# A change to a kernel

A Trainium2 kernel in Tile. Each change is traced through the code before it is run; then its result is given, and at the end why.

## The inputs

From the reference program:

~~~python
D_MODEL = 1024
BATCH = 1
SEQ = 1024
DEPTH = 2
N_MIXERS = 2
N_A_LAYERS = (DEPTH + 1) // 2
N_B_LAYERS = DEPTH // 2
HGRN_EXPAND = 128
HGRN_HEADS = D_MODEL // HGRN_EXPAND
HGRN_HEAD_K = HGRN_EXPAND
HGRN_HEAD_V = D_MODEL // HGRN_HEADS
HGRN_CHUNK = 32
CONV_WIDTH = 31
D_FF = 4 * D_MODEL
DEEPNORM_ALPHA = (2.0 * DEPTH) ** 0.25
DEEPNORM_BETA = (8.0 * DEPTH) ** -0.25
LN_EPS = 1e-5
RMS_EPS = 1e-6
GATE_EPS = 1e-6
kernel_name = "hgrn2_conformer_interleaved_deepnorm"
_drawn_inputs = setup_inputs
def setup_inputs(seed: int = 0) -> dict:
    key = jax.random.key(seed)
    ks = jax.random.split(key, 20)
    D, F, K = D_MODEL, D_FF, CONV_WIDTH
    beta = DEEPNORM_BETA
    def nrm(k, shape, scale):
        return jax.random.normal(k, shape, jnp.float32) * scale
    x = nrm(ks[0], (BATCH, SEQ, D), 1.0)
    ln_mix_g = 1.0 + nrm(ks[1], (DEPTH, D), 0.02)
    ln_mix_b = nrm(ks[2], (DEPTH, D), 0.02)
    ln_ffn_g = 1.0 + nrm(ks[3], (DEPTH, D), 0.02)
    ln_ffn_b = nrm(ks[4], (DEPTH, D), 0.02)
    ffn_w1 = nrm(ks[5], (DEPTH, D, F), D ** -0.5 * beta)
    ffn_w2 = nrm(ks[6], (DEPTH, F, D), F ** -0.5 * beta)
    col_scale = jnp.concatenate([jnp.ones((2 * D,), jnp.float32), jnp.full((D,), beta, jnp.float32),
                                 jnp.ones((D,), jnp.float32)])
    a_w_in = nrm(ks[7], (N_A_LAYERS, D, 4 * D), D ** -0.5) * col_scale
    a_lb_logits = nrm(ks[8], (N_A_LAYERS, D), 0.5)
    a_norm_g = 1.0 + nrm(ks[9], (N_A_LAYERS, D), 0.02)
    a_w_out = nrm(ks[10], (N_A_LAYERS, D, D), D ** -0.5 * beta)
    b_w_pw1 = nrm(ks[11], (N_B_LAYERS, D, 2 * D), D ** -0.5)
    b_b_pw1 = nrm(ks[12], (N_B_LAYERS, 2 * D), 0.02)
    b_w_dw = nrm(ks[13], (N_B_LAYERS, K, D), K ** -0.5)
    b_b_dw = nrm(ks[14], (N_B_LAYERS, D), 0.02)
    b_ln_g = 1.0 + nrm(ks[15], (N_B_LAYERS, D), 0.02)
    b_ln_b = nrm(ks[16], (N_B_LAYERS, D), 0.02)
    b_w_pw2 = nrm(ks[17], (N_B_LAYERS, D, D), D ** -0.5 * beta)
    b_b_pw2 = nrm(ks[18], (N_B_LAYERS, D), 0.02)
    return {"x": x, "ln_mix_g": ln_mix_g, "ln_mix_b": ln_mix_b, "ln_ffn_g": ln_ffn_g, "ln_ffn_b": ln_ffn_b,
            "ffn_w1": ffn_w1, "ffn_w2": ffn_w2,
            "a_w_in": a_w_in, "a_lb_logits": a_lb_logits, "a_norm_g": a_norm_g, "a_w_out": a_w_out,
            "b_w_pw1": b_w_pw1, "b_b_pw1": b_b_pw1, "b_w_dw": b_w_dw, "b_b_dw": b_b_dw,
            "b_ln_g": b_ln_g, "b_ln_b": b_ln_b, "b_w_pw2": b_w_pw2, "b_b_pw2": b_b_pw2}
def setup_inputs(seed=0):
    import zlib
    import numpy as np
    out = dict(_drawn_inputs(seed))
    spreads = {}
    factors = {'a_norm_g': 8.0,
     'b_b_pw1': 8.0,
     'b_b_dw': 7.133,
     'b_ln_g': 8.0,
     'b_ln_b': 8.0,
     'b_b_pw2': 4.16}
    for name, (base, spread) in spreads.items():
        noise = np.random.default_rng([zlib.crc32(name.encode()), seed]).standard_normal(out[name].shape)
        drawn = base * np.exp(spread * noise) if base else spread * noise
        out[name] = __import__('jax').numpy.asarray(drawn.astype(out[name].dtype))
    for name, factor in factors.items():
        out[name] = (out[name] * factor).astype(out[name].dtype)
    return out
~~~

## The kernel

This version passes the check below. Parts that the changes do not touch are left out, as marked.

~~~python
from contextlib import ExitStack
import concourse.bass as bass
import concourse.tile as tile
from concourse import mybir
from concourse.masks import make_identity
F32 = mybir.dt.float32
F32R = mybir.dt.float32r
I32 = mybir.dt.int32
AF = mybir.ActivationFunctionType
ALU = mybir.AluOpType
PSUM = bass.MemoryType.PSUM
P = 128
D = 1024
S = 1024
KB = D // P
H = 8
HT = 512
NTB = HT // P
TAPS = 31
PAD = TAPS - 1
NFC = 8
ALPHA = 4.0 ** 0.25
LN_EPS = 1e-5
RMS_EPS = 1e-6
# ... lines 25 to 30 stand in the diff
        self.queue, self.todo = [], []
    def plan(self, aps):
        self.todo.extend(aps)
    def load(self):
        nc = self.nc
        src = self.todo.pop(0)
        raw = self.raw.tile([P, 1024], F32, tag="raw", name="raw")
        nc.sync.dma_start(out=raw, in_=src)
        slot = self.pool.tile([P, 2, 1024], F32R, tag=self.tag, name=self.tag, bufs=self.bufs)
        nc.scalar.copy(out=slot[:, 0, :], in_=raw)
        nc.vector.tensor_tensor(out=slot[:, 1, :], in0=raw, in1=slot[:, 0, :].bitcast(F32), op=ALU.subtract)
        self.queue.append(slot)
    def ahead(self, n):
        while self.todo and len(self.queue) < n:
            self.load()
    def take(self, n=1):
# ... lines 47 to 52 stand in the diff
    xpool = ctx.enter_context(tc.tile_pool(name="xpool", bufs=2))
    ypool = ctx.enter_context(tc.tile_pool(name="ypool", bufs=2))
# ... lines 55 to 62 stand in the diff
        n = len(parts)
        for i, ((lh, ll), (rh, rl)) in enumerate(parts):
# ... lines 65 to 90 stand in the diff
    one = cst.tile([P, 1], F32, name="one")
    nc.gpsimd.memset(one, 1.0)
    def power_m_half(dst, src, n):
        nc.gpsimd.tensor_tensor(out=dst, in0=src, in1=nhalf[:, :n], op=ALU.pow)
    lg = par[:, LB : LB + H]
    sm = cst.tile([P, 4, H], F32, name="sm")
    lb, oml = cst.tile([P, H], F32, name="lb"), cst.tile([P, H], F32, name="oml")
    nc.vector.tensor_tensor(out=sm[:, 0], in0=lg, in1=lg, op=ALU.subtract)
    nc.scalar.activation(sm[:, 1], sm[:, 0], AF.Exp)
    nc.vector.reciprocal(sm[:, 2], sm[:, 1])
    nc.vector.tensor_tensor(out=sm[:, 3], in0=sm[:, 1], in1=sm[:, 2], op=ALU.mult)
    nc.vector.tensor_tensor(out=lb, in0=sm[:, 3], in1=sm[:, 3], op=ALU.subtract)
    nc.vector.tensor_scalar(out=oml, in0=lb, scalar1=-1.0, scalar2=1.0, op0=ALU.mult, op1=ALU.add)
    y = [ypool.tile([P, NTB, D], F32, tag="y", name=f"o{h}") for h in range(2)]
# ... lines 105 to 110 stand in the diff
        for t in qn + kn + at:
            nc.gpsimd.memset(t, 0.0)
        count = {"nk": 0, "at": 0}
        def lr(t, n):
            v = t.rearrange("p (b h n) -> p b h n", h=2, n=n)
            return v[:, :, 0, :], v[:, :, 1, :]
        def last(v, n):
            return v[:, :, n - 1 : n].to_broadcast([P, v.shape[1], n])
# ... lines 119 to 125 stand in the diff
            k = p1.tile([P, HT], F32, tag="k", name="k")
            nc.scalar.activation(k, zf, AF.Sigmoid)
            nc.vector.tensor_scalar(out=k, in0=k, scalar1=oml[:, h : h + 1], scalar2=lb[:, h : h + 1], op0=ALU.mult, op1=ALU.add)
            F = p1.tile([P, HT], F32, tag="F", name="F")
            nc.vector.tensor_scalar(out=F, in0=k, scalar1=GATE_EPS, scalar2=None, op0=ALU.max)
            nc.scalar.activation(k, k, AF.Identity, bias=one, scale=-1.0)
            G = p1.tile([P, HT], F32, tag="G", name="G")
            (f_l, f_r), (g_l, g_r) = lr(F, 1), lr(G, 1)
            nc.scalar.copy(out=g_l, in_=f_r)
            nc.gpsimd.memset(g_r, 1.0)
            mul(f_r, f_r, f_l)
            def double(n):
                (f_l, f_r), (g_l, g_r) = lr(F, n), lr(G, n)
                mul(g_l, g_l, last(f_r, n))
                mul(f_r, f_r, last(f_l, n))
            double(2)
            (f_l, f_r), (g_l, g_r) = lr(F, 4), lr(G, 4)
            rc = p1.tile([P, HT], F32, tag="rc", name="rc", bufs=1)
            (r_l, r_r) = lr(rc, 4)
            nc.vector.reciprocal(r_l, g_l)
            nc.vector.reciprocal(r_r, f_r)
            qd = p1.tile([P, HT], F32, tag="qd", name="qd")
            kd = p1.tile([P, HT], F32, tag="kd", name="kd")
# ... lines 149 to 155 left out
            pd = ps1.tile([P, NTB, P], F32, tag="pd", name="pd")
            for c in range(NTB):
                nc.tensor.matmul(pd[:, c, :], kd[:, c * P : (c + 1) * P], qd[:, c * P : (c + 1) * P], start=True, stop=True)
            def put(i, ps):
                nc.vector.copy_predicated(A, mask[:, i : i + 1, :].to_broadcast([P, NTB, P]).bitcast(I32), ps)
            put(0, pd)
            double(4)
            pc = None
            for n in (8, 16, 32, 64):
                i = count["nk"] % 2
                count["nk"] += 1
                mul(lr(qn[i], n)[1], lr(q, n)[1], lr(F, n)[1])
                mul(lr(kn[i], n)[0], lr(k, n)[0], lr(G, n)[0])
                if n == 8:
                    pe = ps1.tile([P, NTB, P], F32, tag="pe", name="pe")
                elif n == 16:
                    pc = ps1.tile([P, NTB, P], F32, tag="pc", name="pc")
                for c in range(NTB):
                    if n <= 16:
                        nc.tensor.matmul(
                            (pe if n == 8 else pc)[:, c, :], kn[i][:, c * P : (c + 1) * P], qn[i][:, c * P : (c + 1) * P], start=True, stop=True
                        )
                    else:
                        for s in range(0, P, 2 * n):
                            nc.tensor.matmul(
                                pc[s : s + n, c, s + n : s + 2 * n],
                                kn[i][:, c * P + s : c * P + s + n],
                                qn[i][:, c * P + s + n : c * P + s + 2 * n],
                                start=True,
                                stop=True,
                            )
                if n == 8:
                    put(1, pe)
                double(n)
            put(2, pc)
            mul(q, q, F)
# ... lines 192 to 198 stand in the diff
            nc.scalar.copy(out=kt, in_=pk)
            po = ps1.tile([P, NTB, P], F32, tag="po", name="po")
            for c in range(NTB):
                vc = vt[:, half * NTB + c, (h % 2) * P : (h % 2 + 1) * P]
                if state is None:
                    nc.tensor.matmul(po[:, c, :], A[:, c, :], vc, start=True, stop=True)
                else:
                    nc.tensor.matmul(po[:, c, :], A[:, c, :], vc, start=True, stop=False)
                    nc.tensor.matmul(po[:, c, :], q[:, c * P : (c + 1) * P], state, start=False, stop=True)
                if half == 1 and c == NTB - 1:
                    break
                pst = ps1.tile([P, P], F32, tag="pst", name="pst")
                nc.tensor.matmul(pst, kt[:, c, :], vc, start=True, stop=True)
                new = p1.tile([P, P], F32, tag="state", name="state")
                if state is None:
                    nc.vector.tensor_copy(out=new, in_=pst)
                else:
                    nc.vector.scalar_tensor_tensor(out=new, in0=state, scalar=dec[:, c : c + 1], in1=pst, op0=ALU.mult, op1=ALU.add)
# ... lines 217 to 247 stand in the diff
                state = None
                for half in range(2):
# ... lines 250 to 287 stand in the diff
                    ps = acc()
                    product(ps, wide(xT[half], t, ws))
                    ov = y[half][:, t, n * HT : (n + 1) * HT]
                    sg = big.tile([P, HT], F32, tag="sg", name="sg")
                    nc.scalar.activation(sg, ps, AF.Sigmoid)
                    nc.vector.tensor_tensor(out=sg, in0=ps, in1=sg, op=ALU.mult)
                    sq = big.tile([P, HT], F32, tag="sq2", name="sq2")
                    nc.scalar.activation(sq, ov, AF.Square)
                    ss = stat.tile([P, 2, 4], F32, tag="ss", name="ss")
                    nc.vector.tensor_reduce(out=ss[:, 0], in_=sq.rearrange("p (a b) -> p a b", a=4), op=ALU.add, axis=mybir.AxisListType.X)
                    nc.gpsimd.tensor_scalar(out=ss[:, 1], in0=ss[:, 0], scalar1=1.0 / P, scalar2=RMS_EPS, op0=ALU.mult, op1=ALU.add)
                    power_m_half(ss[:, 0], ss[:, 1], 4)
                    for j in range(4):
                        oj = ov[:, j * P : (j + 1) * P]
                        nc.vector.scalar_tensor_tensor(
                            out=oj, in0=oj, scalar=ss[:, 0, j : j + 1], in1=sg[:, j * P : (j + 1) * P], op0=ALU.mult, op1=ALU.mult
                        )
                (wa, wb)[n].ahead(4)
                for h in range(4 * n, 4 * n + 4):
# ... lines 307 to 511 stand in the diff
    c = np.ascontiguousarray
    x = i["x"][0]
    r = {"x": c(x), "xT": c(x.reshape(2, HT, KB, P).transpose(0, 3, 2, 1))}
    w = i["a_w_in"][0]
    def cols(m, n):
        return m.reshape(KB, P, n, P).transpose(2, 1, 0, 3)
    def wide(m):
        return m.reshape(4, 2, P, 2, HT).transpose(3, 0, 2, 1, 4)
    r["wqf"] = c(np.stack([cols(w[:, :D], H), cols(w[:, D : 2 * D], H)], 1)).reshape(H, 2, P, 1024)
    r["wv"] = c(w[:, 2 * D : 3 * D].reshape(2, 4, P, 4, 256).transpose(3, 0, 2, 1, 4)).reshape(4, 2, P, 1024)
    r["wg"] = c(wide(w[:, 3 * D :])).reshape(2, 4, P, 1024)
    r["wout"] = c(wide(i["a_w_out"][0])).reshape(2, 4, P, 1024)
    r["wpw2"] = c(wide(i["b_w_pw2"][0])).reshape(2, 4, P, 1024)
    p = i["b_w_pw1"][0]
    r["wpw1"] = c(np.stack([cols(p[:, :D], KB), cols(p[:, D:], KB)], 1)).reshape(KB, 2, P, 1024)
    r["w1"] = c(np.stack([cols(i["ffn_w1"][j], 32) for j in range(2)])).reshape(2, 32, P, 1024)
    r["w2"] = c(i["ffn_w2"].reshape(2, NFC, 2, 2, P, 2, HT).transpose(0, 1, 5, 2, 4, 3, 6)).reshape(2, NFC, 2, 2, P, 1024)
    def chan(v):
        return v.reshape(-1, P).T
    r["par"] = c(
        np.concatenate(
            [chan(i[n][0]) for n in ("a_norm_g", "a_lb_logits", "b_b_pw1", "b_b_dw", "b_ln_g", "b_ln_b")]
            + [i["b_w_dw"][0].reshape(TAPS, KB, P).transpose(2, 1, 0).reshape(P, KB * TAPS)],
# ... lines 535 to 542 left out
    r["mask"] = m
    for n in ("ln_mix_g", "ln_mix_b", "ln_ffn_g", "ln_ffn_b"):
        r[n] = c(i[n])
    r["b_pw2"] = c(i["b_b_pw2"][0])
    return r
def kernel(**inputs):
# ... lines 549 to 552 left out
    for name, a in _layout(inputs).items():
        arrays[f"in_{name}_dram"] = a
        aps[name] = nc.dram_tensor(f"in_{name}_dram", a.shape, mybir.dt.from_np(a.dtype), kind="ExternalInput").ap()
    out = nc.dram_tensor("out_0_dram", (S, D), F32, kind="ExternalOutput").ap()
    with tile.TileContext(nc) as tc, ExitStack() as ctx:
        body(ctx, tc, aps, out)
    r = _run(nc, [arrays], core_ids=[0])
    return r.results[0]["out_0_dram"].reshape(1, S, D)
~~~

## The check

Each version is built for the chip and then run in the instruction-level simulator with its race detector on. The run must end, and the outputs must be finite and agree with the reference within bounds. A version can fail by a data race, a semaphore race, a deadlock, NaN or inf, wrong values, a read of memory that it has not written, or a refusal by the build. The simulator fills memory that was never written with NaN and refuses most reads of bytes that still belong to an earlier tile. Tile gives a tile its slot at its first write; tiles of one tag take their slots in the order in which the code first writes them, while other ready work may be reordered; a deadlock over slots is found when the kernel is built.

## Change 1, to the kernel above

~~~diff
--- before.py
+++ after.py
@@ -25,6 +25,14 @@
 GATE_EPS = 1e-6
 NG, LB, BPW1, BDW, CLG, CLB, TAP = 0, 8, 16, 32, 40, 48, 56
 NPAR = TAP + KB * TAPS
+SKEW0, SKEW1 = 3, 4
+NPOOL = 8
+SEQ = (
+    [("P0", 0), ("U0", 5), ("R", 0.6), ("P0", 1), ("D0", 5), ("P0", 2), ("U0", 6), ("P0", 3), ("D0", 6), ("P0", 4), ("U0", 7), ("P0", 5)]
+    + [("D0", 7), ("R", 0.3), ("P0", 6), ("P0", 7), ("R", 0.7), ("P1", 0), ("P1", 1), ("F", 0), ("R", 0.1), ("P1", 2), ("P1", 3), ("S", 0)]
+    + [("R", 0.6), ("P1", 4), ("UA", 0), ("P1", 5), ("DA", 0), ("P1", 6), ("UA", 1), ("P1", 7), ("DA", 1), ("UA", 2), ("DA", 2)]
+    + [("F", 1), ("UA", 3), ("DA", 3), ("S", 1), ("UB", 0), ("DB", 0), ("UB", 1), ("DB", 1), ("UB", 2), ("DB", 2), ("UB", 3), ("DB", 3)]
+)
 class Slots:
     def __init__(self, nc, pool, raw, tag, bufs):
         self.nc, self.pool, self.raw, self.tag, self.bufs = nc, pool, raw, tag, bufs
@@ -47,6 +55,24 @@
         self.ahead(n)
         got, self.queue = self.queue[:n], self.queue[n:]
         return got
+class Background:
+    def __init__(self):
+        self.jobs, self.rate, self.owed = [], 0.0, 0.0
+    def pump(self, us):
+        self.owed = min(self.owed + us * self.rate, 8.0)
+        while self.jobs and self.owed > 0:
+            self.step()
+        if not self.jobs:
+            self.owed = 0.0
+    def step(self):
+        try:
+            self.owed -= next(self.jobs[0])
+        except StopIteration:
+            self.jobs.pop(0)
+    def flush(self):
+        while self.jobs:
+            self.step()
+        self.owed = 0.0
 def body(ctx, tc, d, out):
     nc = tc.nc
     cst = ctx.enter_context(tc.tile_pool(name="cst", bufs=1))
@@ -55,8 +81,10 @@
     wpool = ctx.enter_context(tc.tile_pool(name="wpool", bufs=4))
     rpool = ctx.enter_context(tc.tile_pool(name="rpool", bufs=3))
     stat = ctx.enter_context(tc.tile_pool(name="stat", bufs=4))
-    mm = ctx.enter_context(tc.tile_pool(name="mm", bufs=2, space=PSUM))
+    dram = ctx.enter_context(tc.tile_pool(name="dram", bufs=1, space=bass.MemoryType.DRAM))
+    mm = ctx.enter_context(tc.tile_pool(name="mm", bufs=3, space=PSUM))
     wa = Slots(nc, wpool, rpool, "wa", 4)
+    bg = Background()
     def acc():
         return mm.tile([P, HT], F32, tag="mm", name="acc")
     def product(ps, parts):
@@ -65,26 +93,33 @@
             nc.tensor.matmul(ps, lh, rh, start=i == 0, stop=False)
             nc.tensor.matmul(ps, lh, rl, start=False, stop=False)
             nc.tensor.matmul(ps, ll, rh, start=False, stop=i == n - 1)
+        bg.pump(n * 3 * 0.216)
     def two(t, *rest):
         return t[(slice(None), 0) + rest], t[(slice(None), 1) + rest]
-    wa.plan([d["wv"][0, 0], d["wv"][0, 1]])
-    xT = []
+    def narrow(w, xt):
+        return [(two(w, slice(k * P, (k + 1) * P)), two(xt, k)) for k in range(KB)]
+    def wide(xt, t, ws):
+        return [(two(xt, k, slice(t * P, (t + 1) * P)), two(ws[k // 2], slice((k % 2) * HT, (k % 2 + 1) * HT))) for k in range(KB)]
+    def new_xT(name):
+        return xpool.tile([P, 2, KB, HT], F32R, tag="xT", name=name)
     par = cst.tile([P, NPAR], F32, name="par")
-    mask = cst.tile([P, 3, P], F32, name="mask")
     ident = cst.tile([P, P], F32, name="ident")
-    for h in range(2):
-        xt = xpool.tile([P, 2, KB, HT], F32R, tag="xT", name=f"x0T{h}")
+    def load_x(h):
+        xt = new_xT(f"x0T{h}")
         for k in range(0, KB, 2):
             raw = rpool.tile([P, 1024], F32, tag="raw", name="rawx")
             nc.sync.dma_start(out=raw, in_=d["xT"][h, :, k : k + 2, :].rearrange("p k t -> p (k t)"))
             rv = raw.rearrange("p (k t) -> p k t", k=2)
             nc.scalar.copy(out=xt[:, 0, k : k + 2, :], in_=rv)
             nc.vector.tensor_tensor(out=xt[:, 1, k : k + 2, :], in0=rv, in1=xt[:, 0, k : k + 2, :].bitcast(F32), op=ALU.subtract)
-        if h == 0:
-            wa.ahead(2)
-        xT.append(xt)
-    nc.sync.dma_start(out=par, in_=d["par"])
-    nc.sync.dma_start(out=mask, in_=d["mask"])
+        return xt
+    for h in range(H):
+        wa.plan([d["wqf"][h, 0], d["wqf"][h, 1]])
+    wa.plan([d["wg"][0, i] for i in range(4)])
+    wa.ahead(1)
+    xT = [load_x(0)]
+    wa.ahead(2)
+    nc.gpsimd.dma_start(out=par, in_=d["par"])
     make_identity(nc, ident)
     nhalf = cst.tile([P, 8], F32, name="nhalf")
     nc.gpsimd.memset(nhalf, -0.5)
@@ -105,6 +140,12 @@
     with tc.tile_pool(name="p1", bufs=2, reuse_waits="tile") as p1, tc.tile_pool(
         name="ps1", bufs=1, space=PSUM, reuse_waits="tile"
     ) as ps1:
+        wv = Slots(nc, p1, rpool, "wv", 2)
+        wv.plan([d["wv"][p, i] for p in range(H // 2) for i in range(2)])
+        wv.ahead(2)
+        xT.append(load_x(1))
+        mask = p1.tile([P, 3, P], F32, tag="mask", name="mask", bufs=1)
+        nc.gpsimd.dma_start(out=mask, in_=d["mask"])
         qn = [p1.tile([P, HT], F32, tag=f"qn{i}", name=f"qn{i}", bufs=1) for i in range(2)]
         kn = [p1.tile([P, HT], F32, tag=f"kn{i}", name=f"kn{i}", bufs=1) for i in range(2)]
         at = [p1.tile([P, NTB, P], F32, tag=f"at{i}", name=f"at{i}", bufs=1) for i in range(2)]
@@ -119,7 +160,7 @@
         def mul(o, a, b):
             nc.vector.tensor_tensor(out=o, in0=a, in1=b, op=ALU.mult)
         def recurrence(h, half, zq, zf, vt, state):
-            sq = p1.tile([P, HT], F32, tag="sq", name="sq")
+            sq = p1.tile([P, HT], F32, tag="sq", name="sq", bufs=1)
             nc.scalar.activation(sq, zq, AF.Sigmoid)
             q = p1.tile([P, HT], F32, tag="q", name="q")
             mul(q, zq, sq)
@@ -192,7 +233,7 @@
             mul(k, k, G)
             dec = p1.tile([P, NTB], F32, tag="dec", name="dec")
             nc.scalar.copy(out=dec, in_=F.rearrange("p (c n) -> p c n", n=P)[:, :, P - 1])
-            pk = ps1.tile([P, NTB, P], F32, tag="pk", name="pk")
+            pk = ps1.tile([P, NTB, P], F32, tag="pd", name="pk")
             for c in range(NTB):
                 nc.tensor.transpose(pk[:, c, :], k[:, c * P : (c + 1) * P], ident)
             kt = p1.tile([P, NTB, P], F32, tag="kt", name="kt")
@@ -217,31 +258,22 @@
                 state = new
             nc.scalar.copy(out=y[half][:, :, h * P : (h + 1) * P], in_=po)
             return state
+        vts = {}
+        def values(pair, tb):
+            if tb == 0:
+                vts[pair] = p1.tile([P, 2 * NTB, 2 * P], F32, tag="v", name="v"), wv.take(2)
+            vt, ws = vts[pair]
+            ps = acc()
+            for j in range(2):
+                half, t = divmod(tb + j, NTB)
+                product(
+                    ps[:, j * 256 : (j + 1) * 256],
+                    [(two(xT[half], k, slice(t * P, (t + 1) * P)), two(ws[k // 4], slice((k % 4) * 256, (k % 4 + 1) * 256))) for k in range(KB)],
+                )
+            nc.scalar.copy(out=vt[:, tb : tb + 2, :], in_=ps.rearrange("p (a b) -> p a b", a=2))
+            if tb == 2 * NTB - 2:
+                wv.ahead(2)
         for pair in range(H // 2):
-            for h in (2 * pair, 2 * pair + 1):
-                wa.plan([d["wqf"][h, 0], d["wqf"][h, 1]])
-            if pair + 1 < H // 2:
-                wa.plan([d["wv"][pair + 1, 0], d["wv"][pair + 1, 1]])
-            else:
-                wa.plan([d["wg"][0, i] for i in range(4)])
-            ws = wa.take(2)
-            wa.ahead(2)
-            vt = p1.tile([P, 2 * NTB, 2 * P], F32, tag="v", name="v")
-            for tb in range(0, 2 * NTB, 2):
-                ps = acc()
-                for j in range(2):
-                    half, t = divmod(tb + j, NTB)
-                    product(
-                        ps[:, j * 256 : (j + 1) * 256],
-                        [
-                            (
-                                two(xT[half], k, slice(t * P, (t + 1) * P)),
-                                two(ws[k // 4], slice((k % 4) * 256, (k % 4 + 1) * 256)),
-                            )
-                            for k in range(KB)
-                        ],
-                    )
-                nc.scalar.copy(out=vt[:, tb : tb + 2, :], in_=ps.rearrange("p (a b) -> p a b", a=2))
             for h in (2 * pair, 2 * pair + 1):
                 wq, wf = wa.take(2)
                 wa.ahead(2)
@@ -250,38 +282,63 @@
                     zs = []
                     for w in (wq, wf):
                         ps = acc()
-                        product(ps, [(two(w, slice(k * P, (k + 1) * P)), two(xT[half], k)) for k in range(KB)])
+                        product(ps, narrow(w, xT[half]))
                         zs.append(ps)
-                    state = recurrence(h, half, zs[0], zs[1], vt, state)
+                    if h == 0:
+                        for tb in range(half * NTB, (half + 1) * NTB, 2):
+                            values(0, tb)
+                    state = recurrence(h, half, zs[0], zs[1], vts[pair][0], state)
+                    if pair + 1 < H // 2:
+                        values(pair + 1, 4 * (h % 2) + 2 * half)
     wbpool = ctx.enter_context(tc.tile_pool(name="wbpool", bufs=4, reuse_waits="tile"))
     gbpool = ctx.enter_context(tc.tile_pool(name="gbpool", bufs=1, reuse_waits="tile"))
-    aux = ctx.enter_context(tc.tile_pool(name="aux", bufs=3, space=PSUM, reuse_waits="tile"))
-    mm2 = ctx.enter_context(tc.tile_pool(name="mm2", bufs=3, space=PSUM, reuse_waits="tile"))
+    aux = ctx.enter_context(tc.tile_pool(name="aux", bufs=2, space=PSUM, reuse_waits="tile"))
     wb = Slots(nc, wbpool, rpool, "wb", 4)
     flip = [0]
+    more = []
     def acc():
         flip[0] += 1
-        if flip[0] % 5 < 2:
-            return mm.tile([P, HT], F32, tag="mm", name="acc")
-        return mm2.tile([P, HT], F32, tag="mm2", name="acc2")
-    def split(xt, k, tsl, ps, scale=None):
-        hi, lo = xt[:, 0, k, tsl], xt[:, 1, k, tsl]
+        if more and flip[0] % (3 + more[0][1]) >= 3:
+            return more[0][0].tile([P, HT], F32, tag="mm2", name="acc2", bufs=more[0][1])
+        return mm.tile([P, HT], F32, tag="mm", name="acc")
+    def split(hi, lo, ps, scale=None):
         if scale is None:
             nc.scalar.copy(out=hi, in_=ps)
             nc.vector.tensor_tensor(out=lo, in0=ps, in1=hi.bitcast(F32), op=ALU.subtract)
         else:
             nc.scalar.activation(hi, ps, AF.Copy, scale=scale)
             nc.vector.scalar_tensor_tensor(out=lo, in0=ps, scalar=scale, in1=hi.bitcast(F32), op0=ALU.mult, op1=ALU.subtract)
-    def wide(xt, t, ws):
-        return [(two(xt, k, slice(t * P, (t + 1) * P)), two(ws[k // 2], slice((k % 2) * HT, (k % 2 + 1) * HT))) for k in range(KB)]
+    def vec(src, tag):
+        t = gbpool.tile([P, D], F32, tag=tag, name=tag)
+        nc.sync.dma_start(out=t, in_=src.partition_broadcast(P))
+        return t
+    def rstd_of(yt):
+        bs = stat.tile([P, 2, 6], F32, tag="bs", name="bs")
+        for j in range(2):
+            nc.vector.bn_stats(bs[:, j], yt[:, j * HT : (j + 1) * HT])
+        mv = stat.tile([P, 4], F32, tag="mv", name="mv")
+        nc.vector.bn_aggr(mv[:, 0:2], bs)
+        nc.gpsimd.tensor_scalar(out=mv[:, 2:3], in0=mv[:, 1:2], scalar1=LN_EPS, scalar2=None, op0=ALU.add)
+        power_m_half(mv[:, 3:4], mv[:, 2:3], 1)
+        return mv[:, 0:1], mv[:, 3:4]
+    def norm(yt, g, b):
+        mu, rs = rstd_of(yt)
+        nc.vector.scalar_tensor_tensor(out=yt, in0=yt, scalar=mu, in1=g, op0=ALU.subtract, op1=ALU.mult)
+        nc.vector.scalar_tensor_tensor(out=yt, in0=yt, scalar=rs, in1=b, op0=ALU.mult, op1=ALU.add)
+    def turn(yh, t, xt):
+        for k in range(0, KB, 4):
+            pt = aux.tile([P, 4, P], F32, tag="tp", name="pt")
+            for j in range(4):
+                nc.tensor.transpose(pt[:, j, :], yh[:, t, (k + j) * P : (k + j + 1) * P], ident)
+            split(xt[:, 0, k : k + 4, t * P : (t + 1) * P], xt[:, 1, k : k + 4, t * P : (t + 1) * P], pt)
     oT = []
-    wb.plan([d["wg"][1, i] for i in range(4)])
+    wb.plan([d["wg"][1, i] for i in range(4)] * 2 + [d["wout"][1, i] for i in range(4)])
     wa.plan([d["wg"][0, i] for i in range(4)] + [d["wout"][0, i] for i in range(4)])
-    wb.plan([d["wg"][1, i] for i in range(4)] + [d["wout"][1, i] for i in range(4)])
     wb.ahead(4)
-    with tc.tile_pool(name="p2", bufs=2, reuse_waits="tile") as big:
+    with tc.tile_pool(name="p2", bufs=2, reuse_waits="tile") as big, tc.tile_pool(name="mm2", bufs=3, space=PSUM, reuse_waits="tile") as mm2:
+        more.append((mm2, 3))
         for half in range(2):
-            ot = xpool.tile([P, 2, KB, HT], F32R, tag="xT", name=f"oT{half}")
+            ot = new_xT(f"oT{half}")
             for n in range(2):
                 ws = (wa, wb)[n].take(4)
                 for t in range(NTB):
@@ -307,205 +364,258 @@
                     pt = aux.tile([P, HT], F32, tag="tp", name="pt")
                     for t in range(NTB):
                         nc.tensor.transpose(pt[:, t * P : (t + 1) * P], y[half][:, t, h * P : (h + 1) * P], ident)
-                    split(ot, h, slice(0, HT), pt, par[:, NG + h : NG + h + 1])
+                    split(ot[:, 0, h, :], ot[:, 1, h, :], pt, par[:, NG + h : NG + h + 1])
             oT.append(ot)
-    def vec(src, tag):
-        t = gbpool.tile([P, D], F32, tag=tag, name=tag)
-        nc.sync.dma_start(out=t, in_=src.partition_broadcast(P))
-        return t
-    def rstd_of(yt):
-        bs = stat.tile([P, 2, 6], F32, tag="bs", name="bs")
-        for j in range(2):
-            nc.vector.bn_stats(bs[:, j], yt[:, j * HT : (j + 1) * HT])
-        mv = stat.tile([P, 4], F32, tag="mv", name="mv")
-        nc.vector.bn_aggr(mv[:, 0:2], bs)
-        nc.gpsimd.tensor_scalar(out=mv[:, 2:3], in0=mv[:, 1:2], scalar1=LN_EPS, scalar2=None, op0=ALU.add)
-        power_m_half(mv[:, 3:4], mv[:, 2:3], 1)
-        return mv[:, 0:1], mv[:, 3:4]
-    def norm(yt, g, b):
-        mu, rs = rstd_of(yt)
-        nc.vector.scalar_tensor_tensor(out=yt, in0=yt, scalar=mu, in1=g, op0=ALU.subtract, op1=ALU.mult)
-        nc.vector.scalar_tensor_tensor(out=yt, in0=yt, scalar=rs, in1=b, op0=ALU.mult, op1=ALU.add)
-    def turn(yh, t, xt):
-        for k in range(0, KB, 4):
-            pt = aux.tile([P, 4, P], F32, tag="tp", name="pt")
-            for j in range(4):
-                nc.tensor.transpose(pt[:, j, :], yh[:, t, (k + j) * P : (k + j + 1) * P], ident)
-            hi, lo = xt[:, 0, k : k + 4, t * P : (t + 1) * P], xt[:, 1, k : k + 4, t * P : (t + 1) * P]
-            nc.scalar.copy(out=hi, in_=pt)
-            nc.vector.tensor_tensor(out=lo, in0=pt, in1=hi.bitcast(F32), op=ALU.subtract)
-    def new_xT(name):
-        return xpool.tile([P, 2, KB, HT], F32R, tag="xT", name=name)
-    g, b = vec(d["ln_mix_g"][0], "g"), vec(d["ln_mix_b"][0], "b")
-    y = [ypool.tile([P, NTB, D], F32, tag="y", name=f"y{h}") for h in range(2)]
-    for half in range(2):
-        nc.sync.dma_start(out=y[half], in_=d["x"][half * HT : (half + 1) * HT].rearrange("(t p) c -> p t c", p=P))
-    wa.plan([d["w1"][0, i] for i in range(4 * NFC)])
-    wb.plan([d["w2"][0, c, n, kp] for c in range(NFC) for n in range(2) for kp in range(2)])
-    x1T = []
-    ws = [wa.take(4), wb.take(4)]
-    for half in range(2):
-        xt = new_xT(f"x1T{half}")
+        g, b = vec(d["ln_mix_g"][0], "g"), vec(d["ln_mix_b"][0], "b")
+        y = [ypool.tile([P, NTB, D], F32, tag="y", name=f"y{h}") for h in range(2)]
+        for half in range(2):
+            nc.sync.dma_start(out=y[half], in_=d["x"][half * HT : (half + 1) * HT].rearrange("(t p) c -> p t c", p=P))
+        wa.plan([d["w1"][0, i] for i in range(4 * (NFC - SKEW0))])
+        wb.plan([d["w2"][0, c, n, kp] for c in range(NFC - SKEW0) for n in range(2) for kp in range(2)])
+        x1T = []
+        ws = [wa.take(4), wb.take(4)]
+        for half in range(2):
+            xt = new_xT(f"x1T{half}")
+            for t in range(NTB):
+                for n in range(2):
+                    ps = acc()
+                    product(ps, wide(oT[half], t, ws[n]))
+                    yv = y[half][:, t, n * HT : (n + 1) * HT]
+                    nc.vector.scalar_tensor_tensor(out=yv, in0=yv, scalar=ALPHA, in1=ps, op0=ALU.mult, op1=ALU.add)
+                norm(y[half][:, t, :], g, b)
+                turn(y[half], t, xt)
+            x1T.append(xt)
+        more.pop()
+    def hidden(big, bufs):
+        return [big.tile([P, 2, 2, HT], F32R, tag="h", name="h", bufs=bufs) for _ in range(2)]
+    def up(big, hh, j, w1, xt):
+        ps = acc()
+        product(ps, narrow(w1, xt))
+        r = big.tile([P, HT], F32, tag="r", name="r")
+        nc.scalar.activation(r, ps, AF.Relu)
+        hi, lo = two(hh[j // 2], j % 2)
+        nc.scalar.activation(hi, r, AF.Square)
+        nc.scalar.activation(r, r, AF.Square)
+        nc.vector.tensor_tensor(out=lo, in0=r, in1=hi.bitcast(F32), op=ALU.subtract)
+    def down(yh, hh, w2, first, after=None):
         for t in range(NTB):
             for n in range(2):
                 ps = acc()
-                product(ps, wide(oT[half], t, ws[n]))
-                yv = y[half][:, t, n * HT : (n + 1) * HT]
-                nc.vector.scalar_tensor_tensor(out=yv, in0=yv, scalar=ALPHA, in1=ps, op0=ALU.mult, op1=ALU.add)
-            norm(y[half][:, t, :], g, b)
-            turn(y[half], t, xt)
-        x1T.append(xt)
-    def ffn(big, xT, after):
-        for c in range(NFC):
-            w1 = wa.take(4)
-            hs = []
-            def up(half):
-                hh = [big.tile([P, 2, 2, HT], F32R, tag="h", name="h", bufs=4) for _ in range(2)]
-                for j in range(4):
-                    ps = acc()
-                    product(ps, [(two(w1[j], slice(k * P, (k + 1) * P)), two(xT[half], k)) for k in range(KB)])
-                    r = big.tile([P, HT], F32, tag="r", name="r", bufs=3)
-                    nc.scalar.activation(r, ps, AF.Relu)
-                    hi, lo = two(hh[j // 2], j % 2)
-                    nc.scalar.activation(hi, r, AF.Square)
-                    nc.scalar.activation(r, r, AF.Square)
-                    nc.vector.tensor_tensor(out=lo, in0=r, in1=hi.bitcast(F32), op=ALU.subtract)
-                hs.append(hh)
-            def down(half, w2):
-                for t in range(NTB):
-                    for n in range(2):
-                        ps = acc()
-                        product(
-                            ps,
-                            [
-                                (two(hs[half][k // 2], k % 2, slice(t * P, (t + 1) * P)), two(w2[2 * n + k // 2], slice((k % 2) * HT, (k % 2 + 1) * HT)))
-                                for k in range(4)
-                            ],
-                        )
-                        yv = y[half][:, t, n * HT : (n + 1) * HT]
-                        if c == 0:
-                            nc.vector.scalar_tensor_tensor(out=yv, in0=yv, scalar=ALPHA, in1=ps, op0=ALU.mult, op1=ALU.add)
-                        else:
-                            nc.vector.tensor_tensor(out=yv, in0=yv, in1=ps, op=ALU.add)
-                    if c == NFC - 1:
-                        after(half, t)
-            wb.ahead(4)
-            w2 = None
-            if c < NFC - 1:
-                up(0)
-                up(1)
-                wa.ahead(4)
-                w2 = wb.take(4)
-                down(0, w2)
-                down(1, w2)
+                product(
+                    ps,
+                    [
+                        (two(hh[k // 2], k % 2, slice(t * P, (t + 1) * P)), two(w2[2 * n + k // 2], slice((k % 2) * HT, (k % 2 + 1) * HT)))
+                        for k in range(4)
+                    ],
+                )
+                yv = yh[:, t, n * HT : (n + 1) * HT]
+                if first:
+                    nc.vector.scalar_tensor_tensor(out=yv, in0=yv, scalar=ALPHA, in1=ps, op0=ALU.mult, op1=ALU.add)
+                else:
+                    nc.vector.tensor_tensor(out=yv, in0=yv, in1=ps, op=ALU.add)
+            if after:
+                after(t)
+    def chunk_both(big, xT, first, after=None):
+        wb.ahead(4)
+        hs = [hidden(big, 4) for _ in range(2)]
+        for j in range(4):
+            (w1,) = wa.take(1)
+            for half in range(2):
+                up(big, hs[half], j, w1, xT[half])
+            wa.ahead(3)
+        w2 = wb.take(4)
+        for half in range(2):
+            down(y[half], hs[half], w2, first, after and (lambda t, half=half: after(half, t)))
+    def chunk_up(big, xt):
+        wb.ahead(4)
+        hh = hidden(big, 2)
+        for j in range(4):
+            (w1,) = wa.take(1)
+            up(big, hh, j, w1, xt)
+            wa.ahead(3)
+        return hh
+    def chunk_down(hh, half, first, after=None):
+        down(y[half], hh, wb.take(4), first, after)
+        wb.ahead(4)
+    g, b = vec(d["ln_ffn_g"][0], "g"), vec(d["ln_ffn_b"][0], "b")
+    with tc.tile_pool(name="p4", bufs=3, reuse_waits="tile") as big, tc.tile_pool(name="mm4", bufs=3, space=PSUM, reuse_waits="tile") as mm4:
+        more.append((mm4, 3))
+        for c in range(NFC - SKEW0):
+            chunk_both(big, x1T, c == 0)
+        more.pop()
+    def w1s(layer, c):
+        return [d["w1"][layer, 4 * c + i] for i in range(4)]
+    def w2s(layer, c):
+        return [d["w2"][layer, c, n, kp] for n in range(2) for kp in range(2)]
+    def pws(j):
+        return [d["wpw1"][j, 1], d["wpw1"][j, 0]]
+    tail = list(range(NFC - SKEW0, NFC))
+    x2T, sT, x3T = [None, None], [None, None], [None, None]
+    ct = [None, None]
+    kept = [dram.tile([NTB, P, D], F32, name=f"kept{h}") for h in range(2)]
+    with tc.tile_pool(name="mid", bufs=2, reuse_waits="tile") as big, tc.tile_pool(name="mmid", bufs=1, space=PSUM, reuse_waits="tile") as mmid:
+        more.append((mmid, 1))
+        halo = big.tile([P, KB, PAD], F32, tag="halo", name="halo", bufs=1)
+        def pointwise(half, j):
+            wG, wA = wa.take(2)
+            pg, pa = acc(), acc()
+            product(pg, narrow(wG, x2T[half]))
+            product(pa, narrow(wA, x2T[half]))
+            wa.ahead(3)
+            sg = big.tile([P, HT], F32, tag="r", name="sg")
+            nc.scalar.activation(sg, pg, AF.Sigmoid, bias=par[:, BPW1 + KB + j : BPW1 + KB + j + 1])
+            u = big.tile([P, PAD + HT], F32, tag="u", name="u", bufs=5)
+            if half == 0:
+                nc.gpsimd.memset(u[:, :PAD], 0.0)
             else:
-                w2 = wb.take(4)
-                up(0)
-                down(0, w2)
-                up(1)
-                wa.ahead(4)
-                down(1, w2)
-    wa.plan([d["wpw1"][j, i] for half in range(2) for j in range(KB) for i in range(2)])
-    g, b = vec(d["ln_ffn_g"][0], "g"), vec(d["ln_ffn_b"][0], "b")
-    x2T = [None, None]
-    def after0(half, t):
-        if t == 0:
-            x2T[half] = new_xT(f"x2T{half}")
-        norm(y[half][:, t, :], g, b)
-        turn(y[half], t, x2T[half])
-    with tc.tile_pool(name="p4", bufs=2, reuse_waits="tile") as big:
-        ffn(big, x1T, after0)
-    with ExitStack() as ctx2:
-        big = ctx2.enter_context(tc.tile_pool(name="p5", bufs=2, reuse_waits="tile"))
-        bp2 = vec(d["b_pw2"], "g")
-        halo = big.tile([P, KB, PAD], F32, tag="halo", name="halo", bufs=1)
-        wb.plan([d["wpw2"][0, i] for i in range(4)])
-        wa.plan([d["wpw2"][1, i] for i in range(4)])
-        NP_ = 8
-        ND = TAPS - NP_
-        sT = []
-        for half in range(2):
-            ct = big.tile([P, NTB, D], F32, tag="ct", name="ct", bufs=1)
-            for j in range(KB):
-                wA, wG = wa.take(2)
-                pa, pg = acc(), acc()
-                for w, ps in ((wG, pg), (wA, pa)):
-                    product(ps, [(two(w, slice(k * P, (k + 1) * P)), two(x2T[half], k)) for k in range(KB)])
-                wa.ahead(2)
-                sg = big.tile([P, HT], F32, tag="sg", name="sg")
-                nc.scalar.activation(sg, pg, AF.Sigmoid, bias=par[:, BPW1 + KB + j : BPW1 + KB + j + 1])
-                u = big.tile([P, PAD + HT], F32, tag="u", name="u", bufs=3)
-                if half == 0:
-                    nc.gpsimd.memset(u[:, :PAD], 0.0)
-                else:
-                    nc.scalar.copy(out=u[:, :PAD], in_=halo[:, j, :])
-                nc.vector.scalar_tensor_tensor(out=u[:, PAD:], in0=pa, scalar=par[:, BPW1 + j : BPW1 + j + 1], in1=sg, op0=ALU.add, op1=ALU.mult)
-                if half == 0:
-                    nc.scalar.copy(out=halo[:, j, :], in_=u[:, HT:])
-                def tap(i):
-                    return par[:, TAP + j * TAPS + i : TAP + j * TAPS + i + 1]
-                ca = big.tile([P, HT], F32, tag="ca", name="ca")
-                cb = big.tile([P, HT], F32, tag="cb", name="cb", bufs=1)
-                nc.vector.tensor_scalar(out=ca, in0=u[:, 0:HT], scalar1=tap(0), scalar2=par[:, BDW + j : BDW + j + 1], op0=ALU.mult, op1=ALU.add)
-                for i in range(1, ND):
-                    nc.vector.scalar_tensor_tensor(out=ca, in0=u[:, i : i + HT], scalar=tap(i), in1=ca, op0=ALU.mult, op1=ALU.add)
-                for i in range(ND, TAPS):
-                    if i == ND:
-                        nc.scalar.activation(cb, u[:, i : i + HT], AF.Copy, scale=tap(i))
+                nc.scalar.copy(out=u[:, :PAD], in_=halo[:, j, :])
+            nc.vector.scalar_tensor_tensor(out=u[:, PAD:], in0=pa, scalar=par[:, BPW1 + j : BPW1 + j + 1], in1=sg, op0=ALU.add, op1=ALU.mult)
+            if half == 0:
+                nc.scalar.copy(out=halo[:, j, :], in_=u[:, HT:])
+            if j == 0:
+                ct[half] = ypool.tile([P, NTB, D], F32, tag="y", name=f"ct{half}")
+            bg.jobs.append(convolve(half, j, u))
+        def convolve(half, j, u):
+            def tap(i):
+                return par[:, TAP + j * TAPS + i : TAP + j * TAPS + i + 1]
+            def sh(i):
+                return u[:, i : i + HT]
+            ca = [mmid.tile([P, HT], F32, tag=f"cv{i}", name=f"cv{i}") for i in range(2)]
+            nd = TAPS - NPOOL
+            nc.vector.tensor_scalar(out=ca[0], in0=sh(0), scalar1=tap(0), scalar2=par[:, BDW + j : BDW + j + 1], op0=ALU.mult, op1=ALU.add)
+            yield 0.6
+            nc.vector.tensor_scalar(out=ca[1], in0=sh(1), scalar1=tap(1), scalar2=None, op0=ALU.mult)
+            yield 0.6
+            cb = None
+            k = nd
+            for i in range(2, nd):
+                if k < TAPS and (k - nd) * (nd - 2) <= (i - 2) * NPOOL:
+                    if cb is None:
+                        cb = big.tile([P, HT], F32, tag="cb", name="cb", bufs=1)
+                        nc.scalar.activation(cb, sh(k), AF.Copy, scale=tap(k))
                     else:
                         tp = big.tile([P, HT], F32, tag="prod", name="prod")
-                        nc.scalar.activation(tp, u[:, i : i + HT], AF.Copy, scale=tap(i))
+                        nc.scalar.activation(tp, sh(k), AF.Copy, scale=tap(k))
                         nc.gpsimd.tensor_tensor(out=cb, in0=cb, in1=tp, op=ALU.add)
-                nc.vector.tensor_tensor(out=ca, in0=ca, in1=cb, op=ALU.add)
-                pt = aux.tile([P, NTB, P], F32, tag="tp", name="pt")
-                for t in range(NTB):
-                    nc.tensor.transpose(pt[:, t, :], ca[:, t * P : (t + 1) * P], ident)
-                nc.scalar.copy(out=ct[:, :, j * P : (j + 1) * P], in_=pt)
-            if half == 0:
-                for hh in range(2):
-                    for t in range(NTB):
-                        yv = y[hh][:, t, :]
-                        nc.vector.scalar_tensor_tensor(out=yv, in0=yv, scalar=ALPHA, in1=bp2, op0=ALU.mult, op1=ALU.add)
+                    k += 1
+                a = ca[i % 2]
+                nc.vector.scalar_tensor_tensor(out=a, in0=sh(i), scalar=tap(i), in1=a, op0=ALU.mult, op1=ALU.add)
+                yield 0.6
+            assert k == TAPS
+            cc = big.tile([P, HT], F32, tag="ca", name="ca", bufs=1)
+            nc.vector.tensor_tensor(out=cc, in0=ca[0], in1=cb, op=ALU.add)
+            yield 0.6
+            nc.vector.tensor_tensor(out=cc, in0=ca[1], in1=cc, op=ALU.add)
+            yield 0.6
+            pt = aux.tile([P, NTB, P], F32, tag="tp", name="pt")
             for t in range(NTB):
-                mu, rs = rstd_of(ct[:, t, :])
-                nc.vector.tensor_scalar(out=ct[:, t, :], in0=ct[:, t, :], scalar1=mu, scalar2=rs, op0=ALU.subtract, op1=ALU.mult)
+                nc.tensor.transpose(pt[:, t, :], cc[:, t * P : (t + 1) * P], ident)
+            nc.scalar.copy(out=ct[half][:, :, j * P : (j + 1) * P], in_=pt)
+            yield 0.0
+        def finish(half):
+            bg.flush()
+            for t in range(NTB):
+                mu, rs = rstd_of(ct[half][:, t, :])
+                nc.vector.tensor_scalar(out=ct[half][:, t, :], in0=ct[half][:, t, :], scalar1=mu, scalar2=rs, op0=ALU.subtract, op1=ALU.mult)
             st = new_xT(f"sT{half}")
             for j in range(KB):
                 pt = aux.tile([P, HT], F32, tag="tp", name="pt")
                 for t in range(NTB):
-                    nc.tensor.transpose(pt[:, t * P : (t + 1) * P], ct[:, t, j * P : (j + 1) * P], ident)
-                z = big.tile([P, HT], F32, tag="ca", name="z")
-                sg = big.tile([P, HT], F32, tag="sg", name="sg")
+                    nc.tensor.transpose(pt[:, t * P : (t + 1) * P], ct[half][:, t, j * P : (j + 1) * P], ident)
+                z = big.tile([P, HT], F32, tag="prod", name="z")
+                sg = big.tile([P, HT], F32, tag="r", name="sg")
                 gj, bj = par[:, CLG + j : CLG + j + 1], par[:, CLB + j : CLB + j + 1]
                 nc.scalar.activation(z, pt, AF.Identity, bias=bj, scale=gj)
                 nc.scalar.activation(sg, pt, AF.Sigmoid, bias=bj, scale=gj)
                 nc.vector.tensor_tensor(out=z, in0=z, in1=sg, op=ALU.mult)
-                split(st, j, slice(0, HT), z)
-            sT.append(st)
-    g, b = vec(d["ln_mix_g"][1], "g"), vec(d["ln_mix_b"][1], "b")
-    wa.plan([d["w1"][1, i] for i in range(4 * NFC)])
-    x3T = []
-    ws = [wb.take(4), wa.take(4)]
-    wb.plan([d["w2"][1, c, n, kp] for c in range(NFC) for n in range(2) for kp in range(2)])
-    for half in range(2):
-        xt = new_xT(f"x3T{half}")
-        for t in range(NTB):
-            for n in range(2):
-                ps = acc()
-                product(ps, wide(sT[half], t, ws[n]))
-                yv = y[half][:, t, n * HT : (n + 1) * HT]
-                nc.vector.tensor_tensor(out=yv, in0=yv, in1=ps, op=ALU.add)
-            norm(y[half][:, t, :], g, b)
-            turn(y[half], t, xt)
-        x3T.append(xt)
+                split(st[:, 0, j, :], st[:, 1, j, :], z)
+            sT[half] = st
+            y[half] = ypool.tile([P, NTB, D], F32, tag="y", name=f"y2{half}")
+            for t in range(NTB):
+                nc.sync.dma_start(out=y[half][:, t, :], in_=kept[half][t])
+        def ended(half):
+            def after(t):
+                if t == 0:
+                    x2T[half] = new_xT(f"x2T{half}")
+                norm(y[half][:, t, :], g, b)
+                turn(y[half], t, x2T[half])
+                nc.sync.dma_start(out=kept[half][t], in_=y[half][:, t, :])
+            return after
+        def second(half):
+            w = [wb.take(4), wa.take(4)]
+            for t in range(NTB):
+                for n in range(2):
+                    yv = y[half][:, t, n * HT : (n + 1) * HT]
+                    nc.vector.scalar_tensor_tensor(out=yv, in0=yv, scalar=ALPHA, in1=bp2[:, n * HT : (n + 1) * HT], op0=ALU.mult, op1=ALU.add)
+            xt = new_xT(f"x3T{half}")
+            g, b = vec(d["ln_mix_g"][1], "g"), vec(d["ln_mix_b"][1], "b")
+            for t in range(NTB):
+                for n in range(2):
+                    ps = acc()
+                    product(ps, wide(sT[half], t, w[n]))
+                    yv = y[half][:, t, n * HT : (n + 1) * HT]
+                    nc.vector.tensor_tensor(out=yv, in0=yv, in1=ps, op=ALU.add)
+                norm(y[half][:, t, :], g, b)
+                turn(y[half], t, xt)
+            wa.ahead(3)
+            wb.ahead(4)
+            x3T[half] = xt
+        steps = [("A0", c) for c in tail]
+        steps += SEQ
+        for op, i in steps:
+            if op == "A0":
+                wa.todo += w1s(0, i)
+                wb.todo += w2s(0, i)
+            elif op == "U0":
+                wa.todo += w1s(0, i)
+            elif op == "D0":
+                wb.todo += w2s(0, i)
+            elif op in ("P0", "P1"):
+                wa.todo += pws(i)
+            elif op == "S":
+                wb.todo += [d["wpw2"][0, k] for k in range(4)]
+                wa.todo += [d["wpw2"][1, k] for k in range(4)]
+            elif op in ("UA", "UB"):
+                wa.todo += w1s(1, i)
+            elif op in ("DA", "DB"):
+                wb.todo += w2s(1, i)
+        hh = None
+        for op, i in steps:
+            if op == "A0":
+                hh = chunk_up(big, x1T[0])
+                chunk_down(hh, 0, False, ended(0) if i == NFC - 1 else None)
+            elif op == "U0":
+                hh = chunk_up(big, x1T[1])
+            elif op == "D0":
+                chunk_down(hh, 1, False, ended(1) if i == NFC - 1 else None)
+            elif op in ("P0", "P1"):
+                pointwise(int(op[1]), i)
+            elif op == "F":
+                finish(i)
+                bp2 = vec(d["b_pw2"], "g")
+            elif op == "S":
+                second(i)
+            elif op in ("UA", "UB"):
+                hh = chunk_up(big, x3T["AB".index(op[1])])
+            elif op in ("DA", "DB"):
+                chunk_down(hh, "AB".index(op[1]), i == 0)
+            elif op == "R":
+                bg.rate = i
+        bg.flush()
+        more.pop()
+    for c in range(SKEW1, NFC):
+        wa.todo += w1s(1, c)
+        wb.todo += w2s(1, c)
     g, b = vec(d["ln_ffn_g"][1], "g"), vec(d["ln_ffn_b"][1], "b")
-    def after1(half, t):
+    def last_norm(half, t):
         norm(y[half][:, t, :], g, b)
         r0 = half * HT + t * P
         nc.sync.dma_start(out=out[r0 : r0 + P, :], in_=y[half][:, t, :])
-    with tc.tile_pool(name="p7", bufs=2, reuse_waits="tile") as big:
-        ffn(big, x3T, after1)
-_SHAPES = {}
+    with tc.tile_pool(name="p7", bufs=3, reuse_waits="tile") as big, tc.tile_pool(name="mm7", bufs=3, space=PSUM, reuse_waits="tile") as mm7:
+        more.append((mm7, 3))
+        for c in range(SKEW1, NFC):
+            chunk_both(big, x3T, False, last_norm if c == NFC - 1 else None)
+        more.pop()
 def _layout(inputs):
     import numpy as np
     i = {k: np.asarray(v) for k, v in inputs.items()}
~~~

### Trace

1. Hunks in order.
- Constants: `SKEW0=3`, `SKEW1=4`, `NPOOL=8`, step list `SEQ`.
- `Background`: convolution generators emitted piecewise from `product` through `bg.pump`.
- `mm` goes to 3 PSUM banks; a DRAM pool is added.
- Loads reordered: `wa` carries `wqf`, `wg`; `par` and `mask` move to the GpSimd queue.
- `wv` slots (p1, 2 bufs); `sq` 1 buf; `pk` shares tag `pd`.
- `values` interleaved with `recurrence`.
- `aux` 2 banks; extra accumulator pools are per phase; `split` takes `hi, lo`.
- FFN split into `chunk_both`, `chunk_up`, `chunk_down`; pools `mid` and `mmid`, the latter with PSUM tags `cv0`, `cv1`, `mm2`; `ct` joins tag `y`; the residual is parked in DRAM `kept`; `g`, `b`, `bp2` tiles re-created.

2. PSUM banks. Phase 1: `mm` 3 + `pd`, `pe`, `pc`, `po`, `pst` 5 = 8. Phases p2, p4, p7: 3 + `aux` 2 + 3 = 8. Mid: 3 + 2 + `mm2` 1 + `cv0` + `cv1` = 8. All fit the 8 banks. `pk` on tag `pd`: `put(0, pd)` is the last read of `pd` and needs nothing from `pk`.

3. Phase 1 accumulators. At h=0, `zq` and `zf` hold two `mm` slots, and `values(0,0)` takes the third. `values(0,2)` needs a fourth; the `values(0,0)` tile frees after its own `nc.scalar.copy`, which needs nothing later. Does every `vt` row get written? Pair 0: half 0 writes tb 0,2 (rows 0-3), half 1 writes tb 4,6, each before its `recurrence`. Pair+1: `4*(h%2)+2*half` gives 0, 2, 4, 6. `wv.ahead(2)` runs at tb=6, after the last reader of both slots. The two groups in one `ps` bank run one after the other, and the Trainium skill (PSUM — Partial Sum Buffer) says a first matmul clears bits, not data, so columns 0-255 survive.

4. Weight queues. `wa`: 16 `wqf`, `wg[0]` twice, `wout[0]`, 20 `w1`, then the `steps` plan in the order of execution. `wb`: `wg[1]` twice, `wout[1]`, 20 `w2`, then the plan. Live tiles: `take(1)` then `ahead(3)` after the readers; `pointwise` takes 2 and prefetches after its products; `second` takes 4 of each; `wb` never queues more than 4. `pws` lists index 1 first and `wG, wA = wa.take(2)`, so the gate still gets index 1. Coverage: layer 0 chunks 0-4 both halves, 5-7 by A0 and U0/D0; layer 1 chunks 0-3 by UA/DA, UB/DB with `first` at i=0, and 4-7 in p7.

5. Tag `xT`, 2 slots. x2T0 needs x1T0 gone: the up of chunk 7 precedes `ended(0)`. x2T1 (D0 7) needs x1T1, last read at U0 7. sT0 (F0) needs x2T0, last read at P0 7. x3T0 (S0): x2T1 is live until P1 7, so the slot must come from sT0.

Is that a cycle? In `second`, `turn(y[half], t, xt)` at t=0 first writes x3T0, while sT0 is still read by `product` for t=1..3. The write is `split` on ScalarE and VectorE, reading `pt` from `aux`. It can be deferred until the t=3 products finish, since tiles get slots at first write and other ready work may be reordered. Those products need `acc` slots, freed by the `yv` adds, and the adds need neither `aux` nor x3T0. With `aux` at 2 slots, only the later transposes stall. No cycle, provided the `acc` tiles are free; background work pumped in between is checked in step 7. The same holds for x1T0 in p2, where oT1 is live and oT0 frees after t=3. sT1 (F1) takes x2T1's slot; x3T1 takes sT1's.

6. Tag `y`, 2 slots. ct0's first write is in `convolve(0,0)`, after y0 was stored to `kept[0]` in A0 7. ct1 and y20 (F0) need the slots of y1, freed at D0 7, and of ct0, last read in `finish(0)`. Is ct1's first write emitted before y20's? P1 0 and P1 1 precede F0, and `finish(0)` starts with `bg.flush()`, which runs every queued job, including (1,0) and (1,1). So ct1 is first written inside that flush or earlier. Live then: ct0 plus one more; y1 is free, so ct1 takes its slot. y20 follows, needing ct0's slot, freed by the transposes of `finish(0)`, which need `aux` and sT0. Two slots suffice throughout.

7. Background and `aux` order. During S0 the rate is 0.1: 8 products × 5.18 × 0.1 ≈ 4.1 owed, plus about 2 from P1 2 and P1 3. A job costs 25 × 0.6 = 15. Job (1,2) is not finished, so its `pt` comes after all of S0's `turn` tiles and does not sit between them. Its `cv`, `cb`, `ca` tiles wait on nothing in S0.

8. Tag `u`, 5 slots. Rate is 0 for P0 0, then 0.6. An up yields 4 × 5.18 × 0.6 = 12.4, a down 8 × 2.59 × 0.6 = 12.4, a pointwise 6.2. Cumulative before each new `u`: P0 1 6.2, P0 2 24.9, P0 3 43.5, so the queue stays at 1-2 jobs and drains by D0 7. P0 6, P0 7 at 0.3: 2 jobs, 3.1 done. P1 0, P1 1 at 0.7: 14.5 more, at most 3 live. After F0: P1 2, 3, 4 give 3 live with 12.4 done; UA 0 reaches 24.8, and later steps keep pace. Never above 5. `halo[:, j]` is written in P0 j before P1 j.

9. Taps. nd=23, condition `(k-23)*21 <= (i-2)*8`: k=23 at i=2, k=24 at i=5, k=30 needs 147 ≤ 8(i-2), i=21. The assert holds. Of taps 0 to 22, the even ones go to `cv0` with the bias, the odd ones to `cv1`. Each VectorE op has one PSUM tensor input, the limit in the PSUM page; writes are fp32; GpSimd touches only `cb`, `tp` in SBUF.

10. Names `g`, `b`, `bp2`. `ended` reads the outer `g, b` = `ln_ffn[0]`, last at D0 7, before F0 makes `bp2` on tag `g`. `second` reads `bp2` in its first loop, then its local `g` takes the slot; those reads need only y20 from `kept`. `bp2` is assigned in `body` before `second` runs. F1's `bp2` waits on S0's norms, already emitted. Residual: alpha·x2 + bias + product, as before. In p2, `x` reload into tag `y` waits on the o-tile transposes, emitted earlier.

11. SBUF per partition, in KiB: xpool 64, ypool 32, wa 32, raw 12, cst about 2 = 142; wb 32, gb 8 = 182. Mid: `h` 2 × 8 = 16, `r` 4, `u` 5 × 2176 B = 10.6, halo 0.94, `cb` 2, `prod` 4, `ca` 2 = 39.6; total about 222. In bytes: 65536 + 32768 + 32768 + 12288 + 32768 + 8192 = 184320; cst 1216 + 512 + about 320 = 2048; stat about 640; mid 40512; sum 227520 against 229376 active. That exceeds ≈208 KiB usable. The passing code's p4 held 182 + `h` 32 + `r` 6 = 220 KiB plus `mask` 1.5 and stat, 227,400 B or so, so the effective limit is above 208 KiB. New p4: 184320 + 2048 + 640 + 32768 + 6144 = 225920. Mid is about 100 B above the passing peak and about 1.8 KiB below 224 KiB. Phase 1 adds `wv` 16, less 2 for `sq`. The new GpSimd-queue DMAs might bring the descriptor scratch into play.

12. Weighing. No certain fault was found. The riskiest points are the mid-phase SBUF total, within 2 KiB of 229376, and x3T0 reusing sT0's slot, closed by the `yv` adds freeing `acc` independently of `turn`. The `kept` round trip uses pool tiles, written in `ended` before the read in `finish`. A pass is expected, with a space refusal or a slot deadlock as the alternatives.

Verdict before the run: it passes the check (chance of passing: 62 in 100).

### Result

The version deadlocked.

~~~text
DeadlockException: Deadlock detected!
Tile wv_447 (needed by I-448, InstTensorCopy from kernel.py::48) is waiting for a slot of tag 'wv' (without tag= or offset=, a tile's tag is its name) of pool 'p1' (bufs=2); all of that tag's slots are held by wv_135, wv_140.
Tile raw_660 (needed by I-661, InstDMACopy from kernel.py::46) is waiting for a slot of tag 'raw' (without tag= or offset=, a tile's tag is its name) of pool 'rpool' (bufs=3); all of that tag's slots are held by raw_445, raw_450, raw_655.
If the tiles on a line above must be live at the same time, raise bufs= for their tag or give some of them another tag.
  line 667, in kernel: with tile.TileContext(nc) as tc, ExitStack() as ctx:
~~~

## Trying a fix

The message has `wv_447` waiting while `wv_135` and `wv_140`, pair 0's weights, hold both `wv` slots. At `h` = 0, `half` = 0 the change emits `values(0, 0)` and `values(0, 2)`, then the recurrence, then `values(1, 0)`. That call's `wv.take(2)` loads pair 1 into an empty queue, but `values(0, 4)` and `values(0, 6)`, still reading pair 0's weights, come only at `half` = 1. The load needs slots whose last readers follow it in code order. `raw_445` and `raw_450` are stuck with it; by the count of instructions `raw_655` and `raw_660` belong to the `wv.ahead(2)` at `tb` = 6. The trigger is `range(half * NTB, (half + 1) * NTB, 2)`. Pair 0 must be read fully before `values(1, 0)`; a third or fourth `wv` buffer would cost 8 or 16 KiB per partition that is hardly there. No other printed `take` precedes its slots' last readers this way.

~~~diff
--- before.py
+++ after.py
@@ -285,6 +285,6 @@
                         product(ps, narrow(w, xT[half]))
                         zs.append(ps)
-                    if h == 0:
-                        for tb in range(half * NTB, (half + 1) * NTB, 2):
+                    if h == 0 and half == 0:
+                        for tb in range(0, 2 * NTB, 2):
                             values(0, tb)
                     state = recurrence(h, half, zs[0], zs[1], vts[pair][0], state)
~~~

All four pair 0 calls now precede `values(1, 0)`, so the `wv.ahead(2)` at `tb` = 6 follows every reader of the old slots, and later pairs already keep that order. `x0T1` is loaded beforehand, and the third `mm` slot rotates through each copy while `zq` and `zf` hold two. No space is added. The risks are hidden ones: the `mid` pool near the SBUF limit, and `x3T0` waiting for `sT0` with two `aux` slots. A pass is more likely than not. Chance of passing: 68 in 100.

The patched version passed the check.

The run confirms that the deadlock is gone and that neither named risk stops the check; the patched version was not run on a chip. The patch cures the fault. It gives up only pair 0's spread over both halves, so the first recurrence follows products that read `xT[1]`. The count of instructions that gives `raw_655` and `raw_660` to the `wv.ahead(2)` at `tb` = 6 crosses no left-out line: counted from `raw_450` through `values(1, 0)`, the two projections of `half` = 1, `values(0, 4)` and `values(0, 6)`, it reaches exactly 655. That call also loaded too early, before pair 1's last three readers; the same patch mends it.

## Why change 1 failed

Tiles of one tag are first written in code order, by the check's stated rule. The closing edge is the `mm` tag: the tile of `values(1, 0)` comes before those of the two late pair 0 calls, and its first matmul needs the new weights. The earlier kernel kept these weights in the 4-slot `wa` and emitted a pair's four blocks in one loop.

On a chip. The build stops while the instructions are being ordered, so no program exists and nothing reaches a chip.

The trace in hindsight. Step 3 went wrong with "`wv.ahead(2)` runs at tb=6, after the last reader of both slots." It assumed that this line alone loads `wv` tiles in the loop, but the printed `take` calls `self.ahead(n)`.

The step checked that pair 0 and pair+1 each cover tb 0, 2, 4, 6, but never merged the two lists. The merged order for h=0 is (0,0), (0,2), (1,0), (0,4), (0,6), (1,2). At (1,0), four `wv` tiles must be live in 2 slots.

The quoted claim is false as well: at `values(0,6)` the queue is empty again, so `ahead(2)` loads pair 2 while pair 1 still has three readers to come. Step 4 counted live tiles for `wa` and `wb` only.

Step 11's terms do add up to 227520 B, but its `cst` and `stat` terms are rough: padded to 32 bytes, the printed tiles give 1984 and 512 B, so 227328 B. Steps 7 and 8 also credit P1 2 with work, though `finish(0)` left no jobs and `pump` then sets `owed` to 0 (so 11.4, not 12.4, by P1 4). Step 8's queue does not quite drain by D0 7 either, since that down gives 12.4 to a job of 15. None of these slips bears on the deadlock. The patched version keeps that `mid` pool and the x3T0 slot reuse named in step 12, and neither stopped its build or simulator run.

To carry over. When a change interleaves the work of consecutive loop trips that draw on a small tile tag, write out the merged emission order and count the live tiles at every call that can load, including a `take` that refills an empty queue. A load placed before the last reader of the slot it needs deadlocks when its consumer's tile of another tag must be written before that reader's tile.
